# A change to a kernel

A Trainium2 kernel in raw Bass. Each change is traced through the code before it is run; then its result is given, and at the end why.

## The inputs

From the reference program:

~~~python
D_MODEL = 1024
BATCH = 1
SEQ = 512
DEPTH = 1
CHUNK = 64
HEAD_DIM = 64
N_HEADS_FOX = 8
N_HEADS_CHUNK = 8
WIDTH_FOX = N_HEADS_FOX * HEAD_DIM
WIDTH_CHUNK = N_HEADS_CHUNK * HEAD_DIM
LEFT_CHUNKS = 8
BAND_CHUNKS = LEFT_CHUNKS + 1
REL_CLIP = 128
Q_BLOCK = 128
D_FF = 2816
CONV_WIDTH = 3
LN_EPS = 1e-5
N_MOD = 6
PROJ_SIZES = (WIDTH_FOX, WIDTH_FOX, WIDTH_FOX, N_HEADS_FOX,
              WIDTH_CHUNK, WIDTH_CHUNK, WIDTH_CHUNK, D_MODEL, D_MODEL)
PROJ_COLS = sum(PROJ_SIZES)
N_META = 16
EPS = 1e-6
ATT_HEADS = 8
ATT_KV_HEADS = 2
ATT_HEAD_DIM = 64
WINDOW = 128
WINDOW_CHUNKS = WINDOW // CHUNK
GLA_HEADS = 4
GLA_DK = 64
GLA_DV = 128
GLA_GATE_RANK = 16
GLA_GATE_TEMP = 16.0
ATT_Q = ATT_HEADS * ATT_HEAD_DIM
ATT_KV = ATT_KV_HEADS * ATT_HEAD_DIM
GLA_QK = GLA_HEADS * GLA_DK
GLA_V = GLA_HEADS * GLA_DV
SPLITS = (ATT_Q, ATT_KV, ATT_KV, GLA_QK, GLA_QK, GLA_V, GLA_V, GLA_GATE_RANK, D_MODEL, D_MODEL)
_drawn_inputs = setup_inputs
def setup_inputs(seed=0):
    out = dict(first_inputs(seed))
    for name, value in second_inputs(seed + 1).items():
        if name != "x":
            out[name + "_2"] = value
    return out
def setup_inputs(seed=0):
    import zlib
    import numpy as np
    out = dict(_drawn_inputs(seed))
    spreads = {}
    factors = {'rel_bias': 4.532,
     'conv_b': 8.0,
     'b_ada': 5.327,
     'ln1_b': 4.207,
     'ln2_b': 4.463,
     'ffn1_norm_2': 5.965,
     'mix_norm_2': 4.459,
     'gla_gate_b_2': 4.647,
     'gla_out_norm_2': 23.419,
     'att_sinks_2': 64.0,
     'ffn2_norm_2': 21.76}
    for name, (base, spread) in spreads.items():
        noise = np.random.default_rng([zlib.crc32(name.encode()), seed]).standard_normal(out[name].shape)
        drawn = base * np.exp(spread * noise) if base else spread * noise
        out[name] = __import__('jax').numpy.asarray(drawn.astype(out[name].dtype))
    for name, factor in factors.items():
        out[name] = (out[name] * factor).astype(out[name].dtype)
    return out
~~~

## The kernel

This version passes the check below. Parts that the changes do not touch are left out, as marked.

~~~python
from contextlib import ExitStack
import concourse.bass as bass
from concourse import mybir
FP32 = mybir.dt.float32
F32R = mybir.dt.float32r
BF16 = mybir.dt.bfloat16
ACT = mybir.ActivationFunctionType
ALU = mybir.AluOpType
AX = mybir.AxisListType
P = 128
D = 1024
KT = D // P
SEQ = 512
META = 16
TOK = SEQ + META
# ... lines 16 to 22 left out
FH = FT // 2
# ... lines 24 to 60 left out
    done = 0
# ... lines 62 to 68 left out
        self.c, self.at, self.words, self.held, self.n = chunk, array_index, words, held, n_batches
def plan():
    stages, c, held, seen = {}, 0, [0, 0], {}
# ... lines 72 to 79 left out
class At:
    def __init__(self, base, step=0, i=0):
        self.base, self.step, self.i = base, step, i
    def __add__(self, k):
        return At(self.base + k, self.step, self.i)
    @property
    def n(self):
        return self.step * self.i + self.base if self.step else self.base
    @property
    def half(self):
        return (self.step // 2) * self.i + self.base // 2 if self.step else self.base // 2
    @property
    def odd(self):
        return self.base % 2
def build_program(nc, wts, wfg, wlow, wdown, wada, cond, vecs, xT, metaT, gate_w, band_rel, cf, cb, cw, cs, out):
    st, words = plan()
    n_chunks = len(words)
    with ExitStack() as ctx:
        def sb(name, shape, dt, scope=ctx):
            return scope.enter_context(nc.sbuf_tensor(name, shape, dt))
        sems = {}
        def sem(name):
            if name not in sems:
                sems[name] = ctx.enter_context(nc.semaphore(name))
            return sems[name]
# ... lines 105 to 111 left out
        H_hi = sb("H_hi", [P, KT, TOK], F32R)
        with ExitStack() as over:
            SQ = sb("SQ", [P, KT, TOK], FP32, over)
        H_lo = sb("H_lo", [P, KT, TOK], F32R)
        T = sb("T", [P, 3 * 2 * TOK], FP32)
# ... lines 117 to 121 left out
        inv_d = sb("inv_d", [P, P], FP32)
        eps_ln = sb("eps_ln", [P, 1], FP32)
        eps_rms = sb("eps_rms", [P, 1], FP32)
# ... lines 125 to 131 left out
        BAND = T[:, 0:2 * D].rearrange("p (h c) -> p h c", h=HEADS)
        OSIDE, OSUM = T[:, 2 * D:2 * D + SEQ], T[:, 2 * D + SEQ:2 * D + 2 * SEQ]
        TA, TB, TC = (T[:, n * 2 * TOK:(n + 1) * 2 * TOK].rearrange("p (m t) -> p m t", m=2) for n in range(3))
        GW = TC[0:RANK, 1, 0:2 * P]
        ident, exch, tri = CF[:, 0:P], CF[:, P:2 * P], CF[:, 2 * P:3 * P]
        ident_b, causal_b = CB[:, 0:P], CB[:, P:2 * P]
# ... lines 138 to 143 stand in the diff
            DEV = sb("DEV", [P, TOK], FP32, over)
            INV = sb("INV", [P, TOK], FP32, over)
            A_ahead = sb("A_ahead", [P, ADA_AHEAD, D], FP32, over)
        with ExitStack() as over:
# ... lines 148 to 156 left out
            PR = sb("PR", [P, 3, SEQ], FP32, over)
# ... lines 158 to 170 left out
        late = 4 * (5 * 2 * P + 2 * GLA_CHUNKS * P + GLA_HEADS * NB * P + GLA_HEADS * SEQ)
        early = 4 * (4 * SEQ + TOK + (NB + 1) * P + 6 * 3 * P)
        with ExitStack() as over:
# ... lines 174 to 179 left out
            LQ = sb("LQ", [P, 2, TOK], FP32, over)
            LK = sb("LK", [P, 2, TOK], FP32, over)
# ... lines 182 to 188 left out
        with ExitStack() as over:
            KL = sb("KL", [P, NB + 1, 2 * P], FP32, over)
            S = sb("S", [P, 2, GLA_CHUNKS, P], FP32, over)
# ... lines 192 to 197 left out
        psum_free = [sem("psum_free0"), sem("psum_free1")]
# ... lines 199 to 202 left out
        def pview(b, m, tok):
            bank = 4 * b.odd + 2 * m
            return PS[:, bank:bank + 1, :] if tok == SEQ else PS[:, bank:bank + 2, 0:HALF]
        def halves(tile, tok):
            return tile.rearrange("p (a t) -> p a t", a=1 if tok == SEQ else 2)
        def spans(tok):
            return [(0, SEQ)] if tok == SEQ else [(0, HALF), (HALF, HALF)]
        class Attention:
# ... lines 211 to 215 left out
            def sem(self, what):
                return sem(f"att_{what}")
            def reach(self, what, value):
                if what in ("key_max", "sink", "total"):
                    return self.sem(what), value
                return self.sem(what), value + self.before * (HEADS // 2 if what in ("out_hi", "out_lo") else HEADS * NB)
# ... lines 222 to 238 left out
        TURNED, PVOUT = 6, 7
# ... lines 240 to 242 left out
        win = Attention(0, [h for t in range(4) for h in (t, 4 + t)],
                        lambda i: META + P * (1 if i == 0 else 2), window_blocks, WPR, WPT, O2_hi, O2_lo, 0, True)
        class Norm:
            def __init__(self, number, at, tok, center, gain, bias, to, src_ready):
                self.number, self.at, self.tok, self.center = number, at, tok, center
                self.gain, self.bias, self.to, self.src_ready = gain, bias, to, src_ready
            def sem(self, what):
                return sem(f"norm_{what}")
# ... lines 251 to 257 stand in the diff
                return self.sem(what), value + sum(m.count(what) for m in norms[:self.number])
            def src(self, k):
# ... lines 260 to 265 stand in the diff
                return [(PS[:, bank + n, 0:tn], (t0, tn)) for n, (t0, tn) in enumerate(spans(self.tok))]
        MODCOL = {"sh1": 0, "sc1": KT, "g1": 2 * KT, "sh2": 3 * KT, "sc2": 4 * KT, "g2": 5 * KT}
        def modv(name):
            return lambda k: mod[:, MODCOL[name] + k:MODCOL[name] + k + 1]
        def modv1(name):
            return lambda k: mod1[:, MODCOL[name] + k:MODCOL[name] + k + 1]
        def vv(name):
            return lambda k: vec(name, k)
        norms = [
            Norm(0, META, SEQ, True, modv1("sc1"), modv("sh1"), "H", None),
# ... lines 276 to 284 stand in the diff
        def wait_src(eng, n, k):
            if n.src_ready is None:
                eng.wait_ge(sem("x_loaded"), 16)
            elif isinstance(n.src_ready, int):
                eng.wait_ge(*norms[n.src_ready].reach("done", k + 1))
            else:
                eng.wait_ge(sem(n.src_ready), k + 1)
# ... lines 292 to 297 left out
        def retire(ins, s, b):
            return ins.then_inc(psum_free[b.odd], 1)
        def walk(eng, split, s, n, per, body):
            end = s.c + n * per
            after = words[end] if end < n_chunks else 0
# ... lines 303 to 318 left out
        def _(sp):
# ... lines 320 to 362 left out
        def _(pool):
# ... lines 364 to 385 left out
        def _(pe):
            def mm(*a, **kw):
                return nc.tensor.matmul(*a, **kw)
# ... lines 389 to 397 left out
            def normed(n):
                return lambda k: n.reach("done", k + 1)
            def merged(name):
                return lambda k: (sem(f"{name}_lo"), k // 2 + 2)
            def feature_tile(outs, slot, off, stride, ks, act_hi, act_lo, start=True, stop=True, ready=None):
                for n, k in enumerate(ks):
# ... lines 404 to 406 left out
                    for m, (w, x) in enumerate(((wh, act_hi), (wh, act_lo), (wl, act_hi))):
                        for o, (t0, tn) in outs:
                            last = mm(o, w, x[:, k, t0:t0 + tn], start=start and n == 0 and m == 0,
                                      stop=stop and n == len(ks) - 1 and m == 2)
                return last
            def token_tile(o, tok0, slot, off, stride, n_cols, ready=None):
                for k in range(KT):
                    tile_ready(ready, k)
                    a = off + k * stride
                    wh, wl = W_hi[:, slot, a:a + n_cols], W_lo[:, slot, a:a + n_cols]
                    xh, xl = H_hi[:, k, tok0:tok0 + P], H_lo[:, k, tok0:tok0 + P]
                    for m, (x, w) in enumerate(((xh, wh), (xh, wl), (xl, wh))):
                        last = mm(o, x, w, start=k == 0 and m == 0, stop=k == KT - 1 and m == 2)
                return last
# ... lines 421 to 430 stand in the diff
            def statistic(n, bank, tile_of, ready, done):
                for k in range(KT):
                    ready(k)
                    for o, (t0, tn) in n.outs(bank):
                        last = mm(o, inv_d[:, :], tile_of(k)[:, t0:t0 + tn], start=k == 0, stop=k == KT - 1)
                last.then_inc(done, 1)
            def norm(n, after):
                for g in range(2):
                    if after[g]:
                        pe.wait_ge(psum_free[g], after[g])
                if n.center:
                    statistic(n, 4, n.src, lambda k: wait_src(pe, n, k), n.sem("mean"))
                statistic(n, 6, lambda k: SQ[:, k, 0:n.tok], lambda k: pe.wait_ge(*n.reach("squared", k + 1)), n.sem("variance"))
            def attend(a, scores):
                for t in range(a.n + 3):
# ... lines 446 to 450 left out
                    if 2 <= t <= a.n + 1:
# ... lines 452 to 456 left out
                        for n, (col, keys, _) in enumerate(a.blocks(i)):
                            last = nc.tensor.transpose(PS[0:keys, 2 + u % 2, n * P:(n + 1) * P],
                                                       a.probs[:, u % 3, col:col + keys], ident)
                        last.then_inc(a.sem("turned"), 1)
                    if t >= 3:
# ... lines 462 to 468 left out
                        for n, (_, keys, tile) in enumerate(blocks):
                            values = (WV[0:keys, tile, HEAD * half:HEAD * half + HEAD] if a is win
                                      else VT[0:keys, tile, HEAD * h:HEAD * h + HEAD])
                            last = mm(o, values, a.turned[0:keys, v % 3, n * P:(n + 1) * P],
# ... lines 473 to 477 left out
            def front_scores(t):
# ... lines 479 to 487 left out
                bias = BAND[:, h, P:2 * P] if i == 0 else BAND[:, h, :]
                return mm(o[:, max(i - 1, 0) * P:w], exch, bias, start=False, stop=True, skip_group_check=True)
            def front_steps():
                for t in range(STEPS):
                    v = t - 3
                    if v >= 0 and v % NB == NB - 1:
                        n, g, pair, half, _ = unit(v)
# ... lines 495 to 498 left out
                        for j in range(NB):
                            values = VHL[g][:, j, 2 * pair + half, :]
                            for m, part in enumerate((PT_hi, PT_lo)):
                                last = mm(PS[:, PVOUT, j * P:SEQ], values, part[:, j, j * P:SEQ], start=j == 0 and m == 0,
# ... lines 503 to 525 left out
            def front_project(s, k, ready=None):
# ... lines 527 to 531 left out
                if FRONT[k][0] == "V":
                    for blk in range(NB):
                        o = PS[:, front_bank(k, blk // 2), blk % 2 * 256:blk % 2 * 256 + 256]
                        tok0 = META + blk * P
                        for kt in range(KT):
                            wh, wl = (w[:, c.odd, kt * 2 * P:(kt + 1) * 2 * P] for w in (W_hi, W_lo))
                            xh, xl = H_hi[:, kt, tok0:tok0 + P], H_lo[:, kt, tok0:tok0 + P]
                            for m, (x, w) in enumerate(((xh, wh), (xh, wl), (xl, wh))):
                                if (3 * kt + m) % 2 == 0:
                                    yield
                                last = mm(o, x, w, start=kt == 0 and m == 0, stop=kt == KT - 1 and m == 2)
                else:
                    for m in range(2):
                        for kt in range(KT):
# ... lines 546 to 550 left out
                            for n, (w, x) in enumerate(((wh, xh), (wh, xl), (wl, xh))):
                                yield
                                last = mm(PS[:, front_bank(k, m), :], w, x, start=kt == 0 and n == 0,
# ... lines 554 to 564 left out
            def merge(name, o_hi, o_lo):
                s = st[name]
                with pe.Fori(0, 2) as i:
                    for mp in range(2):
# ... lines 569 to 575 left out
                        for m in range(2):
                            for br in range(2):
                                o = PS[:, 4 * b.odd + 2 * m + br, :]
                                last = feature_tile([(o, (0, SEQ))], c.odd, br * 4 * 2 * P + m * P, 2 * P,
                                                    range(4 * br, 4 * br + 4), o_hi, o_lo)
                        last.then_inc(w_used, 1)
            def merge_one():
                s = st["merge1"]
                with pe.Fori(0, 2) as i:
                    for mp in range(2):
                        k = 2 * mp
                        project(s, At(s.c + k, 4, i), At(k, 4, i), SEQ, META)
                        k = 2 * mp + 1
                        c, b = At(s.c + k, 4, i), At(k, 4, i)
                        chunk_ready(c)
                        group_free(s, b)
                        for m in range(2):
                            for br in range(2):
                                o = PS[:, 4 * b.odd + 2 * m + br, :]
# ... lines 595 to 600 stand in the diff
                    for k in range(2):
                        project(s, At(s.c + k), At(k), tok, at, act_hi, act_lo, ready=ready if k == 0 else None)
                with pe.Fori(0 if ready is None else 1, n) as i:
                    for k in range(2):
                        project(s, At(s.c + k, 2, i), At(k, 2, i), tok, at, act_hi, act_lo)
            def down(name, tok, split):
                s = st[name]
                with pe.Fori(0, KT // 2) as i:
                    for b2 in range(2):
                        b = At(b2, 2, i)
                        for half in range(2):
# ... lines 612 to 615 left out
                            pe.wait_ge(split, (FH - 1) // 2 + 1 if half == 0 else FH)
# ... lines 617 to 622 left out
            for half in range(2):
                c = At(s.c + half)
                chunk_ready(c)
                last = feature_tile([(PS[:, front_bank(1, 0), :], (META, SEQ))], c.odd, 0, P, range(4 * half, 4 * half + 4),
                                    H_hi, H_lo, start=half == 0, stop=half == 1, ready=normed(LN_IN))
# ... lines 628 to 637 left out
            for _ in dense:
                pass
            s = st["merge1"]
            pe.wait_ge(psum_free[0], s.held[0])
            pe.wait_ge(psum_free[1], s.held[1])
            pe.wait_ge(sem("f_olo"), HEADS)
            merge_one()
            project_all("out1", 2, SEQ, 0, M_hi, M_lo, ready=merged("merge1"))
            norm(LN_1, st["up1"].held)
            norm(LN_MID, st["up1"].held)
# ... lines 648 to 655 stand in the diff
            for k in range(2):
                project(s, At(s.c + k), At(k), SEQ, META, ready=normed(RMS_MIX) if k == 0 else None)
            c, b = At(s.c + 2), At(2)
            chunk_ready(c)
            group_free(s, b)
            feature_tile(outs_of(b, 0, TOK, 0), c.odd, 0, 2 * P, range(KT), H_hi, H_lo)
# ... lines 662 to 664 left out
            project(s, At(s.c + 3), At(3), TOK, 0, tiles=1)
            b = At(4)
            group_free(s, b)
            pe.wait_ge(psum_free[1], s.held[1] + 2)
            pe.wait_ge(sem("mix_const_loaded"), 48)
            for m in range(2):
                for o, (t0, tn) in outs_of(b, m, TOK, 0):
                    last = mm(o, GW[:, m * P:(m + 1) * P], TC[0:RANK, 0, t0:t0 + tn], start=True, stop=True)
# ... lines 673 to 689 left out
            for n in range(NB + 1):
                t0 = META + n * P if n < NB else 0
                for m in range(2):
                    last = nc.tensor.transpose(PS[:, n // 2, n % 2 * 256 + m * P:n % 2 * 256 + (m + 1) * P],
# ... lines 694 to 696 left out
            for m in range(2):
                for n in range(GLA_CHUNKS):
                    blk, r = (NB, slice(0, META)) if n == 0 else ((n - 1) // 2, rows_of((n - 1) % 2))
                    for hh in range(2):
                        h = 2 * m + hh
                        last = mm(kv_at(m, n)[rows_of(hh), :],
# ... lines 703 to 705 left out
            for h in range(GLA_HEADS):
                if h == GLA_HEADS - 1:
                    pe.wait_ge(sem("state_ready"), 2)
                for n in range(NB):
                    t0 = META + n * P
                    r = rows_of(h % 2)
                    last = mm(PS[:, h, n * P:(n + 1) * P], LK[r, h // 2, t0:t0 + P], LQ[r, h // 2, t0:t0 + P],
# ... lines 713 to 715 left out
            for h in range(GLA_HEADS):
                pe.wait_ge(sem("am_ready"), h + 1)
                for n in range(NB):
                    mm(PS[:, 4 + h, n * P:(n + 1) * P], LV[:, n, h * P:(h + 1) * P], AM[:, h, n, :], start=True, stop=True)
                    for c in (2 * n, 2 * n + 1):
                        r, t0 = rows_of(h % 2), META + c * CHUNK
                        last = mm(PS[:, 4 + h, c * CHUNK:(c + 1) * CHUNK], S[r, h // 2, c, :],
                                  LQ[r, h // 2, t0:t0 + CHUNK], start=False, stop=True, skip_group_check=True)
                last.then_inc(sem("og_raw"), 1)
            for h in range(GLA_HEADS):
                pe.wait_ge(sem("og_squared"), h + 1)
                for n in range(NB):
                    last = mm(PS[:, 0, h * NB + n:h * NB + n + 1], squares(h)[:, n * P:(n + 1) * P], inv_v[:, 0:1],
                              start=True, stop=True)
            last.then_inc(sem("og_sum"), 1)
            pe.wait_ge(sem("og_variance"), 1)
            project(s, At(s.c + 4), At(4), SEQ, META)
            pe.wait_ge(sem("og_inverse"), 1)
            for h in range(GLA_HEADS):
                for n in range(NB):
                    last = mm(PS[:, 4 + h, n * P:(n + 1) * P],
                              small[:, 2, h * NB + n:h * NB + n + 1].to_broadcast([P, P]), ident, start=True, stop=True)
            last.then_inc(sem("og_spread"), 1)
            pe.wait_ge(sem("og_normed"), GLA_HEADS)
            project(s, At(s.c + 5), At(5), SEQ, META)
# ... lines 741 to 748 stand in the diff
        def _(act):
            def activate(*a, **kw):
                return nc.scalar.activation(*a, **kw)
            def split(c, size):
                act.wait_ge(w_loaded[c.odd], (c.half + 1) * 16)
                if not (c.step == 0 and c.base < 2):
                    act.wait_ge(w_used, (c + -1).n)
# ... lines 756 to 762 stand in the diff
                        activate(SQ[:, k, 0:n.tok], n.centred(k), ACT.Square).then_inc(n.sem("squared"), 1)
                else:
                    for k in range(KT):
                        wait_src(act, n, k)
                        if n is RMS_1 and k == 0:
                            act.wait_ge(sem("meta_loaded"), 16)
                        activate(SQ[:, k, 0:n.tok], n.src(k), ACT.Square).then_inc(n.sem("squared"), 1)
                act.wait_ge(*n.reach("variance", 1))
                activate(halves(DEV[:, 0:n.tok], n.tok), n.spread(6), ACT.Sqrt, bias=(eps_ln if n.center else eps_rms)[:, :]
                         ).then_inc(n.sem("deviation"), 1)
                between()
                if n.to == "N":
                    return
                for k in range(KT):
                    act.wait_ge(*n.reach("scaled", k + 1))
                    dst = H_hi[:, k, n.at:n.at + n.tok] if n.to == "H" else n.src(k)
                    if n.bias is None:
                        ins = activate(dst, N2[:, k, 0:n.tok], ACT.Copy)
# ... lines 781 to 786 stand in the diff
                    activate(a.o_hi[:, a.out_at + pair, :], PS[:, 4 + pair % 2, :], ACT.Copy).then_inc(a.sem("out_hi"), 1)
                for t in range(a.n + 2):
                    if t < a.n:
                        h, pair, half, i = a.items[t]
                        act.wait_ge(*a.reach("max", t + 1))
                        if t >= 3:
                            act.wait_ge(*a.reach("turned", t - 2))
                        w = a.width(i)
                        activate(a.probs[:, t % 3, 0:w], PS[:, SCORE_BANK[t % 3], 0:w], ACT.Exp, bias=stat[:, 0, t:t + 1],
                                 accum_out=stat[:, 1, t:t + 1]).then_inc(a.sem("prob"), 1)
                        if a.sinks:
                            activate(stat[:, 4, t:t + 1], vec("sinks", h), ACT.Exp,
                                     bias=stat[:, 0, t:t + 1]).then_inc(a.sem("sink"), 1)
# ... lines 800 to 815 left out
            def front_steps():
                for t in range(UNITS + 6):
                    u = t - 2
                    if 0 <= u < UNITS:
                        n, _, _, _, i = unit(u)
# ... lines 821 to 846 left out
            def front_out(s, k):
                what, g, _ = FRONT[k]
                used(At(s.c + k))
                src = PS[:, front_bank(k, 0):front_bank(k, 0) + 2, :]
# ... lines 851 to 866 left out
            def copies(s, k, plan_of):
# ... lines 868 to 871 left out
                dst, src, scale = plan_of[-1]
# ... lines 873 to 919 left out
            def up_first(name):
                s = st[name]
                def body(i, step, k):
                    c, b = At(s.c + k, step, i), At(k, step, i)
                    if k == 1:
                        act.wait_ge(psum_free[0], i + (s.held[0] + 1))
                        activate(TA[:, :, 0:SEQ], TA[:, :, 0:SEQ], ACT.Silu).then_inc(sem(f"{name}_silu"), 1)
                    used(c)
                    if k == 0:
                        act.wait_ge(sem(f"{name}_prod"), i + 1)
                    for m in range(2):
                        col = i * 2 + (k * FT + m)
                        activate((TA, TB)[k][:, m, 0:SEQ], PS[:, 4 * b.odd + 2 * m, :], ACT.Identity,
                                 bias=vec("conv_b", col), scale=vec("conv_w", col + 2 * 2 * FT)
                                 ).then_inc(sem(f"{name}_tap"), 1)
                    if k == 1:
                        act.wait_ge(sem(f"{name}_prod"), i + 2)
                        activate(G_hi[:, bass.ds(i * 2, 2), 0:SEQ], TC[:, :, 0:SEQ], ACT.Copy).then_inc(sem(f"{name}_hi"), 1)
                walk(act, split, s, FH, 2, body)
# ... lines 939 to 953 stand in the diff
                s = st[name]
                def body(i, step, k):
                    if k == 0:
                        if name == "out1":
                            act.wait_ge(sem("x_again"), 16)
                        activate(X[:, bass.ds(i * (KT // n), KT // n), META:TOK], X[:, bass.ds(i * (KT // n), KT // n), META:TOK],
                                 ACT.Copy, scale=ALPHA).then_inc(sem(f"{name}_alpha"), 1)
                walk(act, split, s, n, per, body)
            def only_split(name, n, per):
                walk(act, split, st[name], n, per, lambda i, step, k: None)
            act.wait_ge(sem("cond_loaded"), 16)
            activate(silu_c[:, :], silu_c[:, :], ACT.Silu).then_inc(sem("silu_c"), 1)
# ... lines 966 to 984 left out
            for at in (0, HEAD):
                ins = activate(F2[at:at + HEADS, :], F[:, 2, :], ACT.Copy)
# ... lines 987 to 992 left out
            act.wait_ge(sem("ada_used"), ADA)
            merge_one()
            scale_residual("out1", 2, 2)
            norm(LN_1)
# ... lines 997 to 1004 stand in the diff
            s = st["win"]
            for k in range(2):
                copies(s, k, tile_plan(k, WQ, 2 * k, QSCALE))
            copies(s, 2, [(halves(WK[:, :], TOK), PS[:, 0:2, 0:HALF], 1.0),
# ... lines 1009 to 1012 left out
            used(At(s.c + k))
            retire(activate(halves(TC[0:RANK, 0, :], TOK), PS[0:RANK, 4:6, 0:HALF], ACT.Copy), s, At(3))
            act.wait_ge(sem("z_ready"), 1)
            for m in range(2):
                ins = activate(halves(TA[:, m, :], TOK), PS[:, 2 * m:2 * m + 2, 0:HALF], ACT.Identity,
                               bias=vec("gla_gate_b", m))
# ... lines 1019 to 1038 left out
            for h in range(GLA_HEADS):
                act.wait_ge(sem("og_raw"), h + 1)
                activate(OG[:, h, :], PS[:, 4 + h, :], ACT.Copy)
                activate(squares(h), PS[:, 4 + h, :], ACT.Square).then_inc(sem("og_squared"), 1)
            act.wait_ge(sem("og_variance"), 1)
            activate(small[:, 1, :], small[:, 0, :], ACT.Sqrt).then_inc(sem("og_deviation"), 1)
            for k in range(4, 6):
                split(At(s.c + k + 1), words[s.c + k + 1])
                used(At(s.c + k))
                if k == 5:
                    act.wait_ge(sem("og_gated"), 1)
                for m in range(2):
                    ins = activate(TA[:, m, 0:SEQ], PS[:, 4 * (k % 2) + 2 * m, :], ACT.Silu)
                retire(ins, s, At(k))
                act.wait_ge(sem("og_gated"), k - 3)
# ... lines 1054 to 1060 stand in the diff
        @block.vector
        def _(dve):
            vector = nc.vector
            def split(c, size):
                dve.wait_ge(w_hi, (c + 1).n)
                vector.tensor_tensor(W_lo[:, c.odd, 0:size], W_raw[:, c.odd, 0:size],
# ... lines 1067 to 1073 stand in the diff
                        vector.tensor_tensor(halves(n.centred(k), n.tok), halves(n.src(k), n.tok), n.spread(4),
                                             ALU.subtract).then_inc(n.sem("centred"), 1)
                between()
                dve.wait_ge(*n.reach("deviation", 1))
                vector.reciprocal(INV[:, 0:n.tok], DEV[:, 0:n.tok]).then_inc(n.sem("inverse"), 1)
                before_scale()
                dve.wait_ge(*n.reach("inverse", 1))
                def leave(k):
                    dve.wait_ge(*n.reach("rounded", k + 1))
                    hi = H_hi[:, k, n.at:n.at + n.tok].bitcast(FP32)
                    lo = H_lo[:, k, n.at:n.at + n.tok]
                    if n.bias is None:
                        ins = vector.tensor_tensor(lo, N2[:, k, 0:n.tok], hi, ALU.subtract)
                    else:
                        ins = vector.scalar_tensor_tensor(out=lo, in0=N2[:, k, 0:n.tok], scalar=n.bias(k), in1=hi,
                                                          op0=ALU.add, op1=ALU.subtract)
                    ins.then_inc(n.sem("done"), 1)
                for k in range(KT):
                    vector.scalar_tensor_tensor(out=N2[:, k, 0:n.tok], in0=n.centred(k), scalar=n.gain(k),
                                                in1=INV[:, 0:n.tok], op0=ALU.mult, op1=ALU.mult
# ... lines 1094 to 1099 stand in the diff
                def put_out(pair):
                    dve.wait_ge(*a.reach("out_hi", pair + 1))
                    at = a.out_at + pair
                    vector.tensor_tensor(a.o_lo[:, at, :], PS[:, 4 + pair % 2, :], a.o_hi[:, at, :].bitcast(FP32),
                                         ALU.subtract).then_inc(a.sem("out_lo"), 1)
                for t in range(a.n + 1):
                    if t < a.n:
                        h, pair, half, i = a.items[t]
                        dve.wait_ge(*a.reach("scores", t + 1))
                        w = a.width(i)
                        if a.sinks:
                            vector.tensor_reduce(stat[:, 3, t:t + 1], PS[:, SCORE_BANK[t % 3], 0:w], AX.X, ALU.max
                                                 ).then_inc(a.sem("key_max"), 1)
                            dve.wait_ge(*a.reach("key_max", t + 1))
# ... lines 1114 to 1129 left out
                        vector.reciprocal(stat[:, 2, u:u + 1], total).then_inc(a.sem("inverse"), 1)
                        dve.wait_ge(*a.reach("inverse", u + 1))
                        vector.tensor_scalar(a.probs[:, u % 3, 0:w], a.probs[:, u % 3, 0:w], stat[:, 2, u:u + 1], None,
                                             ALU.mult).then_inc(a.sem("normed"), 1)
# ... lines 1134 to 1269 left out
            def residual_sum(name, tiles_per_batch, gain, tok, at):
                s = st[name]
                n, per = (2, 2) if tiles_per_batch == 2 else (4, 4)
                def body(i, step, k):
# ... lines 1274 to 1279 left out
                    for m in range(tiles_per_batch):
# ... lines 1281 to 1283 left out
                        if gain is None:
                            ins = vector.tensor_tensor(halves(x, tok), ps, halves(x, tok), ALU.add)
                        else:
                            g = 0.5 if gain == 0.5 else mod1[:, bass.ds(f + MODCOL[gain], 1)]
                            ins = vector.scalar_tensor_tensor(out=halves(x, tok), in0=ps, scalar=g, in1=halves(x, tok),
# ... lines 1289 to 1294 left out
            def up_first(name):
                s = st[name]
                dve.sem_inc(sem(f"{name}_prod"), 1)
                def body(i, step, k):
                    b = At(k, step, i)
                    tile = (TA, TB)[k]
                    for tap in (1, 2):
                        for m in range(2):
# ... lines 1303 to 1307 left out
                            ins = vector.scalar_tensor_tensor(
# ... lines 1309 to 1313 left out
                    if k == 1:
                        dve.wait_ge(psum_free[1], i + (s.held[1] + 1))
                        dve.wait_ge(sem(f"{name}_silu"), i + 1)
                        vector.tensor_tensor(TC[:, :, 0:SEQ], TA[:, :, 0:SEQ], TB[:, :, 0:SEQ], ALU.mult
                                             ).then_inc(sem(f"{name}_prod"), 1)
                        hidden_rest(name, i, SEQ)
                walk(dve, split, s, FH, 2, body)
            def hidden_rest(name, i, tok):
                dve.wait_ge(sem(f"{name}_hi"), i + 1)
                vector.tensor_tensor(G_lo[:, bass.ds(i * 2, 2), 0:tok], TC[:, :, 0:tok],
                                     G_hi[:, bass.ds(i * 2, 2), 0:tok].bitcast(FP32), ALU.subtract
                                     ).then_inc(sem(f"{name}_lo"), 1)
# ... lines 1326 to 1341 stand in the diff
                    if t < ADA_AHEAD:
                        for g, (first, _) in enumerate(ADA_GROUPS):
                            if t == first:
                                dve.wait_ge(sem(f"ada_ahead{g}"), 16)
# ... lines 1346 to 1350 left out
                    vector.scalar_tensor_tensor(out=w, in0=w, scalar=1.0, in1=silu_c[:, :], op0=ALU.mult, op1=ALU.mult,
                                                accum_out=mod[:, t:t + 1]).then_inc(sem("ada_used"), 1)
            def modulation(c0, c1, done):
                dve.wait_ge(sem("ada_used"), c1)
                vector.tensor_tensor(mod[:, c0:c1], mod[:, c0:c1], vec("b_ada", c0, c1 - c0), ALU.add
                                     ).then_inc(sem(done + "_sum"), 1)
# ... lines 1357 to 1405 left out
            merge_one()
            residual_sum("out1", 2, "g1", SEQ, META)
            norm(LN_1)
            norm(LN_MID)
# ... lines 1410 to 1417 stand in the diff
            splits(st["win"], 4)
            attend(win)
            s = st["gla"]
            split(At(s.c + 1), words[s.c + 1])
            dve.wait_ge(psum_free[0], s.held[0])
            vector.scalar_tensor_tensor(out=TB[:, :, :], in0=TA[:, :, :], scalar=-1.0, in1=TA[:, :, :], op0=ALU.mult,
                                        op1=ALU.max).then_inc(sem("z_abs"), 1)
            vector.tensor_scalar(TA[:, :, :], TA[:, :, :], 0.0, None, ALU.min).then_inc(sem("z_min"), 1)
            dve.wait_ge(sem("z_log"), 1)
            dve.wait_ge(sem("z_min"), 1)
            vector.tensor_tensor(TA[:, :, :], TA[:, :, :], TB[:, :, :], ALU.subtract).then_inc(sem("z_logsig"), 1)
# ... lines 1429 to 1434 left out
            for m in range(2):
# ... lines 1436 to 1438 left out
                ins = vector.tensor_tensor(LL[:, m, META:TOK].rearrange("p (n c) -> p n c", c=CHUNK),
# ... lines 1440 to 1443 left out
            for k in range(2):
# ... lines 1445 to 1447 left out
                for m in range(2):
                    ps = pview(At(k), m, TOK)
                    if k == 0:
                        ins = vector.scalar_tensor_tensor(out=halves(LQ[:, m, :], TOK), in0=ps, scalar=HEAD ** -0.5,
                                                          in1=halves(LE[:, m, :], TOK), op0=ALU.mult, op1=ALU.mult)
                    else:
                        vector.tensor_tensor(halves(LK[:, m, :], TOK), halves(TB[:, m, :], TOK), ps, ALU.mult)
                        ins = vector.tensor_tensor(halves(LL[:, m, :], TOK), halves(LL[:, m, :], TOK), ps, ALU.mult)
# ... lines 1456 to 1460 left out
            for n in range(GLA_CHUNKS):
                for m in range(2):
# ... lines 1463 to 1465 left out
                    else:
                        dve.wait_ge(sem("state_ready"), 2 * (n - 1) + m + 1)
                        t = META + n * CHUNK - 1
                        ins = vector.scalar_tensor_tensor(out=S[:, m, n, :], in0=S[:, m, n - 1, :], scalar=LE[:, m, t:t + 1],
# ... lines 1470 to 1489 left out
            for k in range(4, 6):
                if k == 5:
                    split(At(s.c + 6), words[s.c + 6])
                dve.wait_ge(psum_free[k % 2], s.held[k % 2] + k // 2 + 1)
                if k == 5:
                    dve.wait_ge(sem("o2_lo"), 1)
                vector.tensor_tensor(TB[:, :, 0:SEQ], OG[:, 2 * k - 8:2 * k - 6, :], TA[:, :, 0:SEQ], ALU.mult
                                     ).then_inc(sem("og_gated"), 1)
                dve.wait_ge(sem("o2_hi"), k - 3)
                vector.tensor_tensor(O2_lo[:, 2 * k - 4:2 * k - 2, :], TB[:, :, 0:SEQ],
                                     O2_hi[:, 2 * k - 4:2 * k - 2, :].bitcast(FP32), ALU.subtract).then_inc(sem("o2_lo"), 1)
# ... lines 1501 to 1507 stand in the diff
def kernel(**inputs):
    import ml_dtypes
    import numpy as np
    import concourse.bacc as bacc
# ... lines 1512 to 1516 left out
    def down_chunks(w):
        return w.reshape(2, FH, P, KT, P).transpose(3, 0, 2, 1, 4).reshape(2 * KT, P, WD)
# ... lines 1519 to 1556 left out
    reach = (kpos // CHUNK <= qpos // CHUNK) & (kpos // CHUNK >= qpos // CHUNK - 2)
# ... lines 1558 to 1592 left out
~~~

## The check

Each version is built for the chip and then run in the instruction-level simulator with its race detector on. The run must end, and the outputs must be finite and agree with the reference within bounds. A version can fail by a data race, a semaphore race, a deadlock, NaN or inf, wrong values, a read of memory that it has not written, or a refusal by the build. The simulator fills memory that was never written with NaN and refuses most reads of bytes that still belong to an earlier tile.

## Change 1, to the kernel above

~~~diff
--- before.py
+++ after.py
@@ -138,6 +138,7 @@
         with ExitStack() as over:
             G_hi = sb("G_hi", [P, FT, TOK], F32R, over)
             G_lo = sb("G_lo", [P, FT, TOK], F32R, over)
+            RS = sb("RS", [P, TOK], FP32, over)
         with ExitStack() as over:
             N1 = sb("N1", [P, KT, TOK], FP32, over)
             N2 = sb("N2", [P, KT, TOK], FP32, over)
@@ -251,7 +252,9 @@
             def count(self, what):
                 if what in ("mean", "centred") and not self.center:
                     return 0
-                if (what == "scaled" and self.to == "N") or (what == "rounded" and self.to != "H"):
+                if what == "added":
+                    return 3 if self.to == "late" else 0
+                if (what == "scaled" and self.to in ("N", "late")) or (what == "rounded" and self.to not in ("H", "late")):
                     return 0
                 return KT if what in ("centred", "squared", "scaled", "rounded", "done") else 1
             def reach(self, what, value):
@@ -260,6 +263,9 @@
                 return X[:, k, self.at:self.at + self.tok]
             def centred(self, k):
                 return N1[:, k, 0:self.tok] if self.center else self.src(k)
+            @property
+            def late_bank(self):
+                return 7 if self.tok == SEQ else 6
             def spread(self, bank):
                 return PS[:, bank:bank + 1, :] if self.tok == SEQ else PS[:, bank:bank + 2, 0:HALF]
             def outs(self, bank):
@@ -276,9 +282,9 @@
             Norm(1, META, SEQ, True, vv("ln1_g"), vv("ln1_b"), "X", "out1_x"),
             Norm(2, META, SEQ, True, modv1("sc2"), modv("sh2"), "H", 1),
             Norm(3, META, SEQ, True, vv("ln2_g"), vv("ln2_b"), "X", "down1_x"),
-            Norm(4, 0, TOK, False, vv("ffn1_norm"), None, "H", 3),
+            Norm(4, 0, TOK, False, vv("ffn1_norm"), None, "late", 3),
             Norm(5, 0, TOK, False, vv("mix_norm"), None, "H", "down2_x"),
-            Norm(6, META, SEQ, False, vv("ffn2_norm"), None, "H", "out2_x"),
+            Norm(6, META, SEQ, False, vv("ffn2_norm"), None, "late", "out2_x"),
             Norm(7, META, SEQ, False, vv("final_norm"), None, "N", "down3_x"),
         ]
         LN_IN, LN_1, LN_MID, LN_2, RMS_1, RMS_MIX, RMS_2, RMS_OUT = norms
@@ -421,10 +427,12 @@
             def outs_of(b, m, tok, at):
                 v = pview(b, m, tok)
                 return [(v[:, n, 0:tn], (at + t0, tn)) for n, (t0, tn) in enumerate(spans(tok))]
-            def project(s, c, b, tok, at, act_hi=H_hi, act_lo=H_lo, tiles=2, ready=None):
+            def project(s, c, b, tok, at, act_hi=H_hi, act_lo=H_lo, tiles=2, ready=None, before_second=None):
                 chunk_ready(c)
                 group_free(s, b)
                 for m in range(tiles):
+                    if m == 1 and before_second is not None:
+                        before_second()
                     last = feature_tile(outs_of(b, m, tok, at), c.odd, m * P, tiles * P, range(KT), act_hi, act_lo,
                                         ready=ready if m == 0 else None)
                 last.then_inc(w_used, 1)
@@ -595,6 +603,22 @@
                                 last = feature_tile([(o, (0, SEQ))], c.odd, br * 4 * 2 * P + m * P, 2 * P,
                                                     range(4 * br, 4 * br + 4), O_hi, O_lo)
                         last.then_inc(w_used, 1)
+            def late_root(n, after):
+                for g in range(2):
+                    if after[g]:
+                        pe.wait_ge(psum_free[g], after[g])
+                pe.wait_ge(*n.reach("added", 3))
+                for o, (t0, tn) in n.outs(n.late_bank):
+                    last = mm(o, inv_d[:, :], N1[:, 0, t0:t0 + tn], start=True, stop=True)
+                last.then_inc(n.sem("variance"), 1)
+            def project_late(name, n, norm_of, tok, at):
+                s = st[name]
+                project(s, At(s.c), At(0), tok, at, ready=normed(norm_of))
+                late_root(norm_of, s.held)
+                project(s, At(s.c + 1), At(1), tok, at, before_second=lambda: pe.wait_ge(*norm_of.reach("deviation", 1)))
+                with pe.Fori(1, n) as i:
+                    for k in range(2):
+                        project(s, At(s.c + k, 2, i), At(k, 2, i), tok, at)
             def project_all(name, n, tok, at, act_hi=H_hi, act_lo=H_lo, ready=None):
                 s = st[name]
                 if ready is not None:
@@ -648,8 +672,7 @@
             project_all("up1", FH, SEQ, META, ready=normed(LN_MID))
             down("down1", SEQ, sem("up1_lo"))
             norm(LN_2, st["up2"].held)
-            norm(RMS_1, st["up2"].held)
-            project_all("up2", FH, TOK, 0, ready=normed(RMS_1))
+            project_late("up2", FH, RMS_1, TOK, 0)
             down("down2", TOK, sem("up2_lo"))
             norm(RMS_MIX, st["win"].held)
             s = st["win"]
@@ -741,8 +764,7 @@
             pe.wait_ge(sem("o2_lo"), 2)
             merge("merge2", O2_hi, O2_lo)
             project_all("out2", 2, SEQ, 0, M2_hi, M2_lo, ready=merged("merge2"))
-            norm(RMS_2, st["up3"].held)
-            project_all("up3", FH, SEQ, META, ready=normed(RMS_2))
+            project_late("up3", FH, RMS_2, SEQ, META)
             down("down3", SEQ, sem("up3_lo"))
             norm(RMS_OUT, [st["down3"].held[g] + KT // 2 for g in range(2)])
         @block.scalar
@@ -756,7 +778,20 @@
                 activate(W_hi[:, c.odd, 0:size], W_raw[:, c.odd, 0:size], ACT.Copy).then_inc(w_hi, 1)
             def used(c):
                 act.wait_ge(w_used, (c + 1).n)
-            def norm(n, between=lambda: None):
+            def late_tile(n, k):
+                wait_src(act, n, k)
+                if n is RMS_1 and k == 0:
+                    act.wait_ge(sem("meta_loaded"), 16)
+                activate(H_hi[:, k, n.at:n.at + n.tok], n.src(k), ACT.Copy, scale=n.gain(k)).then_inc(n.sem("rounded"), 1)
+            def late_squares(n):
+                for k in range(KT):
+                    wait_src(act, n, k)
+                    activate(N1[:, k, 0:n.tok], n.src(k), ACT.Square).then_inc(n.sem("squared"), 1)
+            def late_root(n):
+                act.wait_ge(*n.reach("variance", 1))
+                activate(halves(RS[:, 0:n.tok], n.tok), n.spread(n.late_bank), ACT.Sqrt, bias=eps_rms[:, :]
+                         ).then_inc(n.sem("deviation"), 1)
+            def norm(n, between=lambda: None, after_tile=lambda k: None):
                 if n.center:
                     for k in range(KT):
                         act.wait_ge(*n.reach("centred", k + 1))
@@ -781,6 +816,9 @@
                     else:
                         ins = activate(dst, N2[:, k, 0:n.tok], ACT.Identity, bias=n.bias(k))
                     ins.then_inc(n.sem("rounded" if n.to == "H" else "done"), 1)
+                    if k:
+                        after_tile(k - 1)
+                after_tile(KT - 1)
             def attend(a):
                 def put_out(pair):
                     act.wait_ge(*a.reach("pv", 2 * NB * (pair + 1)))
@@ -939,15 +977,11 @@
             def up_second(name, tok):
                 s = st[name]
                 def body(i, step, k):
-                    c, b = At(s.c + k, step, i), At(k, step, i)
                     if k == 0:
-                        used(c)
-                        act.wait_ge(psum_free[1], i + s.held[1])
-                        for m in range(2):
-                            ins = activate(halves(TA[:, m, 0:tok], tok), pview(b, m, tok), ACT.Silu)
-                        retire(ins, s, b)
+                        act.wait_ge(psum_free[0], i + (s.held[0] + 1))
+                        activate(TA[:, :, 0:tok], TA[:, :, 0:tok], ACT.Silu).then_inc(sem(f"{name}_silu"), 1)
                     else:
-                        act.wait_ge(psum_free[1], i + (s.held[1] + 1))
+                        act.wait_ge(sem(f"{name}_prod"), i + 1)
                         activate(G_hi[:, bass.ds(i * 2, 2), 0:tok], TC[:, :, 0:tok], ACT.Copy).then_inc(sem(f"{name}_hi"), 1)
                 walk(act, split, s, FH, 2, body)
             def scale_residual(name, n, per):
@@ -997,8 +1031,9 @@
             norm(LN_MID)
             up_first("up1")
             scale_residual("down1", 4, 4)
-            norm(LN_2)
-            norm(RMS_1)
+            norm(LN_2, after_tile=lambda k: late_tile(RMS_1, k))
+            late_squares(RMS_1)
+            late_root(RMS_1)
             up_second("up2", TOK)
             only_split("down2", 4, 4)
             norm(RMS_MIX)
@@ -1054,7 +1089,10 @@
                 activate(O2_hi[:, 2 * k - 4:2 * k - 2, :], TB[:, :, 0:SEQ], ACT.Copy).then_inc(sem("o2_hi"), 1)
             merge("merge2", M2_hi)
             only_split("out2", 2, 2)
-            norm(RMS_2)
+            for k in range(KT):
+                late_tile(RMS_2, k)
+            late_squares(RMS_2)
+            late_root(RMS_2)
             up_second("up3", SEQ)
             only_split("down3", 4, 4)
             norm(RMS_OUT)
@@ -1067,7 +1105,22 @@
                                      W_hi[:, c.odd, 0:size].bitcast(FP32), ALU.subtract).then_inc(w_lo, 1)
             def used(c):
                 dve.wait_ge(w_used, (c + 1).n)
-            def norm(n, between=lambda: None, before_scale=lambda: None):
+            def late_tile(n, k):
+                dve.wait_ge(*n.reach("rounded", k + 1))
+                vector.scalar_tensor_tensor(out=H_lo[:, k, n.at:n.at + n.tok], in0=n.src(k), scalar=n.gain(k),
+                                            in1=H_hi[:, k, n.at:n.at + n.tok].bitcast(FP32), op0=ALU.mult, op1=ALU.subtract
+                                            ).then_inc(n.sem("done"), 1)
+            def late_root(n):
+                dve.wait_ge(*n.reach("squared", KT))
+                for step, w in enumerate((4, 2, 1)):
+                    if step:
+                        dve.wait_ge(*n.reach("added", step))
+                    vector.tensor_tensor(N1[:, 0:w, 0:n.tok], N1[:, 0:w, 0:n.tok], N1[:, w:2 * w, 0:n.tok], ALU.add
+                                         ).then_inc(n.sem("added"), 1)
+                dve.wait_ge(*n.reach("deviation", 1))
+                vector.reciprocal(RS[:, 0:n.tok], RS[:, 0:n.tok]).then_inc(n.sem("inverse"), 1)
+                dve.wait_ge(*n.reach("inverse", 1))
+            def norm(n, between=lambda: None, before_scale=lambda: None, after_tile=lambda k: None):
                 if n.center:
                     dve.wait_ge(*n.reach("mean", 1))
                     for k in range(KT):
@@ -1094,6 +1147,10 @@
                                                 ).then_inc(n.sem("done" if n.to == "N" else "scaled"), 1)
                     if n.to == "H" and k:
                         leave(k - 1)
+                    if k >= 3:
+                        after_tile(k - 3)
+                for k in range(KT - 3, KT):
+                    after_tile(k)
                 if n.to == "H":
                     leave(KT - 1)
             def attend(a):
@@ -1326,16 +1383,19 @@
             def up_second(name, tok):
                 s = st[name]
                 def body(i, step, k):
-                    if k == 0:
-                        return
                     b = At(k, step, i)
                     used(At(s.c + k, step, i))
-                    dve.wait_ge(psum_free[0], i + (s.held[0] + 1))
                     for m in range(2):
-                        ins = vector.tensor_tensor(halves(TC[:, m, 0:tok], tok), halves(TA[:, m, 0:tok], tok),
-                                                   pview(b, m, tok), ALU.mult)
+                        ins = vector.tensor_tensor(halves((TA, TB)[k][:, m, 0:tok], tok), pview(b, m, tok),
+                                                   halves(RS[:, 0:tok], tok), ALU.mult)
                     retire(ins, s, b)
-                    hidden_rest(name, i, tok)
+                    if k == 1:
+                        dve.wait_ge(psum_free[1], i + (s.held[1] + 1))
+                        dve.wait_ge(sem(f"{name}_silu"), i + 1)
+                        vector.tensor_tensor(TC[:, :, 0:tok], TA[:, :, 0:tok], TB[:, :, 0:tok], ALU.mult
+                                             ).then_inc(sem(f"{name}_prod"), 1)
+                        dve.wait_ge(sem(f"{name}_prod"), i + 1)
+                        hidden_rest(name, i, tok)
                 walk(dve, split, s, FH, 2, body)
             def take_ada(t0, t1):
                 for t in range(t0, min(t1, ADA)):
@@ -1410,8 +1470,8 @@
             dve.wait_ge(sem("merge1_lo"), 5)
             up_first("up1")
             residual_sum("down1", 1, "g2", SEQ, META)
-            norm(LN_2)
-            norm(RMS_1)
+            norm(LN_2, after_tile=lambda k: late_tile(RMS_1, k))
+            late_root(RMS_1)
             up_second("up2", TOK)
             residual_sum("down2", 1, 0.5, TOK, 0)
             norm(RMS_MIX)
@@ -1501,7 +1561,9 @@
             dve.wait_ge(sem("o2_lo"), 2)
             merge("merge2", M2_hi, M2_lo)
             residual_sum("out2", 2, None, SEQ, META)
-            norm(RMS_2)
+            for k in range(KT):
+                late_tile(RMS_2, k)
+            late_root(RMS_2)
             up_second("up3", SEQ)
             residual_sum("down3", 1, 0.5, SEQ, META)
             norm(RMS_OUT)
~~~

### Trace

1. The diff in order.
 - `RS` is a [P, TOK] FP32 buffer in the scope of `G_hi`/`G_lo` (+2112 bytes).
 - `count` gains "added" and the kind "late".
 - `late_bank` is PSUM bank 7 for SEQ, banks 6 and 7 for TOK.
 - Norms 4 and 6 become "late".
 - PE: `before_second` in `project`; `late_root` and `project_late` replace `norm`/`project_all` for up2 and up3.
 - ACT: `late_tile`, `late_squares`, `late_root`, and an `after_tile` hook in `norm`. `up_second` now only takes Silu of TA and copies to `G_hi`.
 - DVE: the same helpers but for `late_squares`, a tree of adds in N1, the reciprocal of RS, and an `up_second` that evacuates both groups times RS.
 - Callers: RMS_1 is interleaved into LN_2 by `after_tile`; RMS_2 stands alone.

2. Counts. For norm 4: rounded 8, done 8, squared 8, added 3, variance, deviation and inverse 1 each, scaled 0, mean and centred 0. The increments are 8 in ACT `late_tile`, 8 in DVE `late_tile`, 8 in `late_squares`, 3 adds, and one each of the rest. Totals agree, so norms 5 and 7 still start from right bases.

3. Space. Total SBUF cannot be formed, since most allocations are left out; growth is 2112 bytes, and only where this scope is the peak. `RS` starts 92928 bytes into the shared region; N1, N2, DEV and INV end at 38016. The adds in N1 therefore do not touch RS. `A_ahead` may reach it, but its use belongs to the ada phase before up2.

4. Does N1 alias `G_hi` at a bad moment? N1 is filled by ACT Square, reduced by DVE (`squared` 8, then `added` 1 and 2), and read by PE after `added` 3. ACT writes `G_hi` in `up_second` after its own wait on `variance`, incremented by that PE read. Closed. LN_2's centred values in N1[k] are read by DVE before `scaled`, and ACT waited on `scaled` before its LN_2 tile. Closed.

5. SQ and `H_lo` share an address: SQ's scope closes before `H_lo` is allocated, and both are [P, KT, TOK]. DVE writes `H_lo[:, 0]` while LN_2 is still applying. Had PE finished reading SQ? LN_2's `variance` comes after those reads, then `deviation`, `inverse`, `scaled`, and only then any late tile. Closed.

6. PSUM. For up2, project chunk 0 uses banks 0 to 3. `late_root` uses 6 and 7 after both `psum_free` waits. Chunk 1 tile m=0 uses 4 and 5; m=1 uses 6 and 7 after `pe.wait_ge(*norm_of.reach("deviation", 1))`, the end of ACT's read. For up3 the late bank is 7 and tiles use 4 and 6. No bank conflict.

7. Deadlock? PE project of chunk 0 needs `done`, then `added` 3, then gives `variance`; ACT gives `deviation`; DVE gives `inverse`. Nothing in that chain needs chunk 1. The split inside `walk` is left out, but no printed wait closes a cycle.

8. `up_second`, trip i=0: DVE k=0 writes TA and retires group 0; ACT waits `psum_free[0]` at held+1, Silu gives `silu` 1. DVE k=1 writes TB, waits `silu` 1, multiplies into TC, `prod` 1; ACT copies `G_hi` on `prod` 1; `hidden_rest` waits `hi` 1. In trip 5 the values are 6, and in the last, i=10, they are 11. TA is rewritten only after DVE's own product, whose `prod` was waited on; TC only after `hi`. The added product has one PSUM input and RS in SBUF, legal. Closed.

9. Now the interleaving of LN_2 and RMS_1 on `done`. `sem(self, what)` returns `sem(f"norm_{what}")`: one semaphore for every norm, told apart only by the base in `reach`. LN_2 is kind "X", so ACT increments `done` for its 8 tiles, call them t0 to t7. RMS_1's `done` comes from DVE `late_tile`, L0 to L7, on the same semaphore. The base of LN_2 is 3*8 = 24; of RMS_1, 32. Can L increments land before t7?

10. By hand. ACT: t0; t1 then `after_tile(0)`; t2 then `after_tile(1)`; t3 then `after_tile(2)`; and so on. DVE: scaled 0, 1, 2, 3, then `after_tile(0)`, which waits only for RMS_1 `rounded` 1; then scaled 4, `after_tile(1)`. So L0 runs after ACT's late tile 0, which precedes t2. L0 really does land amid LN_2's increments, and must in normal progress: scaled 4 stands behind L0 on DVE's queue, so t4 cannot run until L0 has been issued.

11. What do the waits then mean? ACT late tile k calls `wait_src`, and `src_ready` is 3, so it waits `norms[3].reach("done", k + 1)` = 25+k.
 - k=0: 25, met by t0.
 - k=1: 26. L0 requires ACT's late tile 0, issued after t1 on ACT's FIFO, so t0 and t1 are the likely pair.
 - k=2: 27. Meant as t0, t1, t2, but t0, t1, L0 also gives 27. Nothing orders L0 (DVE, after `rounded` 1) with t2 (ACT, after `scaled` 3).
 - k=4: 29, reachable by t0, t1, t2 with L0, L1, without t4.
 The wait was to cover t2's write of X[:, 2], read by the next ACT copy. The value can be met by different increments from two engines.

12. Does another wait fix the order? DVE L0 waits on `rounded`, not on LN_2's `done` of later tiles. ACT's t2 waits on `scaled` only. PE's waits at 33 to 40 are equally mixed: 33 may be t0 to t5 with L0 to L2. Could ACT's FIFO itself stand in for the wait? FIFO is issue order; the Trainium skill, on the Vector page, shows a consecutive read-after-write on one engine is not safe without a wait, and the kernel itself waits for these. The data is probably right in time, yet the semaphore order is broken on any schedule.

13. RMS_2. `wait_src` uses "out2_x", a separate semaphore, and no other norm is in progress. Its `done` is increments of one engine only. Sound.

14. Weighing. Space is open but growth is small. Arithmetic is consistent: the root factor is per token and commutes with the projection, applied before Silu and product. The fault met first is the shared `norm_done`, incremented by ACT (LN_2) and DVE (RMS_1) with no order, while ACT waits on LN_2's values, first ambiguous at 27. A race detector would be expected to report a semaphore race there, before any wrong value is compared.

Verdict before the run: it fails with a semaphore race (chance of passing: 6 in 100).

### Result

The version failed with a semaphore race.

~~~text
SemaphoreRace: Activation (I-7360) waits for semaphore $112 norm_done >= 27, which can be met by Activation (I-7354) (incremented it to 27) and also by DVE (I-9442) (incremented it to 29): on hardware the wait may pass after either.
~~~

## Trying a fix

Steps 9 to 11 found it. `norm_done >= 27` is ACT's `wait_src` for RMS_1 tile 2. ACT's increment to 27 belongs to LN_2; DVE's to 29 is RMS_1's, from `late_tile`. Late norms need a separate `done` semaphore and matching bases in `reach`.

~~~diff
--- before.py
+++ after.py
@@ -249,5 +249,5 @@
                 self.gain, self.bias, self.to, self.src_ready = gain, bias, to, src_ready
             def sem(self, what):
-                return sem(f"norm_{what}")
+                return sem("norm_late_done" if what == "done" and self.to == "late" else f"norm_{what}")
             def count(self, what):
                 if what in ("mean", "centred") and not self.center:
@@ -259,5 +259,5 @@
                 return KT if what in ("centred", "squared", "scaled", "rounded", "done") else 1
             def reach(self, what, value):
-                return self.sem(what), value + sum(m.count(what) for m in norms[:self.number])
+                return self.sem(what), value + sum(m.count(what) for m in norms[:self.number] if m.sem(what) is self.sem(what))
             def src(self, k):
                 return X[:, k, self.at:self.at + self.tok]
~~~

LN_2 alone now takes `norm_done` from 24 to 32, all from ACT. RMS_1 and RMS_2 take `norm_late_done` to 8 and 16, all from DVE, and RMS_MIX starts at base 32. The interleaving stays, and PE's `normed` follows through `reach`. The risks are one more semaphore, a left-out use of `norm_done`, and a fault in the new `up_second` or the late root that the first message hid. The printed waits there close, so a pass is likely. Chance of passing: 82 in 100.

The patched version passed the check.

The pass shows that the check finds no fault in any printed or left-out wait with the new bases; the patched version was not run on a chip. The patch cures the fault: above the base of 24, each `done` wait on LN_2 now counts only ACT's increments, and the overlap of LN_2 and RMS_1 stays, for one more semaphore. "Late norms need a separate `done` semaphore" is too strong: a wait for all eight of LN_2's increments before DVE's first `late_tile` would also order them, but only with DVE's late tiles moved behind its LN_2 loop, which gives up DVE's part of that overlap. Where `after_tile` now calls them, that wait would deadlock, since ACT's later LN_2 tiles need `scaled` increments that stand behind it on DVE's queue.

## Why change 1 failed

Where every increment is 1, as on `norm_done`, a wait for a count tells which increments met it only if every increment that it does not count is ordered after the wait, or after the increments that it does count. The name comes from `return sem(f"norm_{what}")`, shared by all norms.

Before the change, RMS_1's `done` came from `leave`. It stood behind `variance`, and so behind ACT's squares of all eight tiles, each of which had waited for LN_2.

Chip harm is unclear. Late tile 2 stands on ACT's own queue, with two activations between it and tile 2's write, while the stale reads that the Trainium skill's Vector page reports are for consecutive operations.

The trace in hindsight. Steps 9 to 11 decided it, and they hold: the trace named the first wait that goes wrong, and the message prints its value.

Step 12 is loose in two places. "PE's waits at 33 to 40 are equally mixed" is so by source, but LN_2 gives only 8 increments, so 32+k+1 needs at least k+1 late ones, which DVE makes in tile order, and those waits still cover their tiles. Its stale-read citation concerns consecutive operations; here two activations lie between.

Steps 3 and 7 rested partly on left-out lines (`A_ahead`, `walk`). The patched version's pass settles space, PSUM and deadlock under the check.

To carry over. When a change interleaves two phases that had run one after the other, check each semaphore that they share by name: a base added for the earlier phase no longer tells whose increments reached the value, if the increments of the two phases can now come in either order.
